# A change to a kernel

A Trainium2 kernel in Tile for eight cores. Each change is traced through the code before it is run; then its result is given, and at the end why.

## The inputs

From the reference program:

~~~python
D_MODEL = 1024
BATCH = 1
SEQ = 1024
DEPTH = 2
CHUNK = 64
Q_BLOCK = 128
N_MIXERS = 2
ATTN_HEADS = 8
ATTN_HEAD_DIM = D_MODEL // (2 * ATTN_HEADS)
ATTN_V_DIM = 2 * ATTN_HEAD_DIM
ROPE_THETA = 10000.0
LAMBDA_STD = 0.1
D_RNN = D_MODEL
RG_BLOCK = 256
RG_HEADS = D_RNN // RG_BLOCK
CONV_WIDTH = 4
RG_C = 8.0
D_FF = 4 * D_MODEL
NORM_EPS = 1e-6
SUBLN_EPS = 1e-5
kernel_name = "hybrid_diffattn_rglru_streaming"
_first_inputs = setup_float32
_narrow_inputs = setup_float32
~~~

The reference program's inputs, by name, type and shape, before any split over the cores:

~~~text
x: bfloat16 [1, 1024, 1024]
mix_norm_g: bfloat16 [2, 1024]
mlp_norm_g: bfloat16 [2, 1024]
attn_w_qkv: bfloat16 [1, 1024, 3072]
attn_w_o: bfloat16 [1, 1024, 1024]
attn_lq1: bfloat16 [1, 64]
attn_lk1: bfloat16 [1, 64]
attn_lq2: bfloat16 [1, 64]
attn_lk2: bfloat16 [1, 64]
attn_subln_g: bfloat16 [1, 128]
rec_w_x: bfloat16 [1, 1024, 1024]
rec_w_y: bfloat16 [1, 1024, 1024]
rec_conv_w: bfloat16 [1, 4, 1024]
rec_conv_b: bfloat16 [1, 1024]
rec_w_a: bfloat16 [1, 4, 256, 256]
rec_b_a: bfloat16 [1, 1024]
rec_w_i: bfloat16 [1, 4, 256, 256]
rec_b_i: bfloat16 [1, 1024]
rec_lambda: bfloat16 [1, 1024]
rec_w_o: bfloat16 [1, 1024, 1024]
mlp_w1: bfloat16 [2, 1024, 4096]
mlp_w2: bfloat16 [2, 4096, 1024]
final_norm_g: bfloat16 [1024]
~~~

## The kernel

This version passes the check below. Lines that stand in the diff are not repeated here, as marked.

~~~python
from contextlib import ExitStack
import numpy as np
import ml_dtypes
import concourse.bass as bass
from concourse import mybir
BF = mybir.dt.bfloat16
F32 = mybir.dt.float32
ACT = mybir.ActivationFunctionType
ALU = mybir.AluOpType
AX = mybir.AxisListType
GROUP = [list(range(8))]
CORES = ("core_a", "core_b", "hbm")
PAIR = ("core_a", "core_b")
BIG = -1.0e30
def input_shard_spec():
    return {
        "rec_w_x": (None, None, PAIR),
        "rec_w_y": (None, None, CORES),
        "rec_conv_w": (None, None, PAIR),
        "rec_conv_b": (None, PAIR),
        "rec_w_a": (None, PAIR, None, "hbm"),
        "rec_w_i": (None, PAIR, None, "hbm"),
        "rec_b_a": (None, CORES),
        "rec_b_i": (None, CORES),
        "rec_lambda": (None, CORES),
        "mlp_w1": (None, None, CORES),
        "mlp_w2": (None, CORES, None),
    }
def _tables():
    d = 64
    inv = 1.0 / (10000.0 ** (np.arange(0, d, 2, dtype=np.float32) / d))
    ang = np.arange(1024, dtype=np.float32)[None, :] * inv[:, None].astype(np.float32)
    cos = np.tile(np.cos(ang), (4, 1))
    sin = np.tile(np.sin(ang), (4, 1))
    ident = np.eye(128, dtype=np.float32)
    rot = np.zeros((128, 128), np.float32)
    for c in (0, 64):
        for j in range(32):
            rot[c + 32 + j, c + j] = -1.0
            rot[c + j, c + 32 + j] = 1.0
    tab = np.concatenate([cos, sin, ident, rot], axis=1).astype(ml_dtypes.bfloat16)
    low = (np.arange(1024) % 128) < 64
    rows = np.zeros((4, 1024), np.float32)
    rows[1] = np.where(low, BIG, 0.0)
    rows[2] = 1.0
    rows[3] = np.where(low, 0.0, 1.0)
    return tab, rows.astype(ml_dtypes.bfloat16)
def kernel(tc, ins, outs):
    nc = tc.nc
    out = outs[0]
    tab_np, rows_np = _tables()
    tab_d = nc.inline_tensor(tab_np, name="ctab")
# ... lines 53 to 149 stand in the diff
        nc.vector.reduce_sum(ls[:, 0:2], lp[:], axis=AX.X)
        nc.scalar.activation(ls[:, 0:2], ls[:, 0:2], ACT.Exp)
        nc.vector.tensor_sub(ls[:, 2:3], ls[:, 1:2], ls[:, 0:1])
        nc.vector.tensor_scalar_add(ls[:, 3:4], ls[:, 2:3], -0.2)
        ps = psb("ps_lam")
# ... lines 155 to 160 stand in the diff
        nc.vector.tensor_tensor(sp[:, 1:2], L, sp[:, 0:1], ALU.min)
        nc.scalar.activation(sp[:, 2:3], sp[:, 1:2], ACT.Exp)
        nc.vector.tensor_scalar_add(sp[:, 3:4], sp[:, 2:3], 1.0)
        nc.scalar.activation(sp[:, 4:5], sp[:, 3:4], ACT.Ln)
        nc.vector.tensor_scalar_add(sp[:, 5:6], sp[:, 3:4], -1.0)
        nc.vector.tensor_sub(sp[:, 5:6], sp[:, 2:3], sp[:, 5:6])
        nc.vector.reciprocal(sp[:, 6:7], sp[:, 3:4])
        nc.vector.tensor_mul(sp[:, 5:6], sp[:, 5:6], sp[:, 6:7])
# ... lines 169 to 452 stand in the diff
~~~

## The check

Each version is built for the chip and then run in the instruction-level simulator with its race detector on. The run must end, and the outputs must be finite and agree with the reference within bounds. A version can fail by a data race, a semaphore race, a deadlock, NaN or inf, wrong values, a read of memory that it has not written, or a refusal by the build. The simulator fills memory that was never written with NaN and refuses most reads of bytes that still belong to an earlier tile. Tile gives a tile its slot at its first write; tiles of one tag take their slots in the order in which the code first writes them, while other ready work may be reordered; a deadlock over slots is found when the kernel is built.

## Change 1, to the kernel above

~~~diff
--- before.py
+++ after.py
@@ -53,97 +53,300 @@
     rows_d = nc.inline_tensor(rows_np, name="crows")
     with (
         tc.sbuf_pool(name="w", bufs=1) as wp,
-        tc.sbuf_pool(name="big", bufs=3) as bp,
         tc.sbuf_pool(name="tmp", bufs=2) as tp,
-        tc.psum_pool(name="pa", bufs=3) as pa,
-        tc.psum_pool(name="pb", bufs=2) as pb,
-        ExitStack() as att_stack,
+        tc.psum_pool(name="pa", bufs=2) as pa,
+        tc.psum_pool(name="pb", bufs=4) as pb,
+        ExitStack() as stack,
     ):
-        ap = att_stack.enter_context(tc.sbuf_pool(name="att", bufs=1))
+        ap = stack.enter_context(tc.sbuf_pool(name="att", bufs=1))
         def psa(name):
             return pa.tile([128, 1024], F32, name=name, tag="A")
         def psb(name, dtype=F32):
             return pb.tile([128, 512 if dtype == F32 else 1024], dtype, name=name, tag="B")
-        def big(name):
-            return bp.tile([128, 8, 1024], BF, name=name, tag="big")
-        pid = nc.sync.partition_id()
-        x_sb = big("x_sb")
-        for t in range(8):
-            nc.sync.dma_start(out=x_sb[:, t, :], in_=ins["x"][0, 128 * t:128 * t + 128, :])
-        vec = wp.tile([64, 128], BF, name="vec")
-        nc.gpsimd.memset(vec[:], 0.0)
-        nc.scalar.dma_start(out=vec[0:16, :], in_=ins["mix_norm_g"].rearrange("l (a p) -> (l a) p", p=128))
-        nc.scalar.dma_start(out=vec[16:32, :], in_=ins["mlp_norm_g"].rearrange("l (a p) -> (l a) p", p=128))
-        tab = ap.tile([128, 2048], BF, name="tab")
         idr = wp.tile([128, 256], BF, name="idr")
         nc.scalar.dma_start(out=idr[:], in_=tab_d[:, 2048:2304])
-        cosT, sinT = tab[:, 0:1024], tab[:, 1024:2048]
         ident, rotm = idr[:, 0:128], idr[:, 128:256]
+        vecA = wp.tile([16, 128], BF, name="vecA")
+        nc.scalar.dma_start(out=vecA[:], in_=ins["mix_norm_g"].rearrange("l (a p) -> (l a) p", p=128))
+        xt = []
+        def load_x(t):
+            xx = ap.tile([128, 1024], BF, name=f"x{t}", tag="x", bufs=4)
+            nc.sync.dma_start(out=xx[:], in_=ins["x"][0, 128 * t:128 * t + 128, :])
+            xt.append(xx)
+        for t in range(4):
+            load_x(t)
+        pid = nc.sync.partition_id()
         wqkv = ap.tile([128, 8, 3, 128], BF, name="wqkv")
-        for j in range(3):
+        for j in (1, 0, 2):
             nc.sync.dma_start(
                 out=wqkv[:, :, j, :],
                 in_=ins["attn_w_qkv"][0, :, bass.ds(pid * 128 + j * 1024, 128)].rearrange("(a p) f -> p a f", p=128),
             )
+        tab = ap.tile([128, 2048], BF, name="tab")
         nc.scalar.dma_start(out=tab[:], in_=tab_d[:, 0:2048])
-        mine = (pid % 2) * 128
-        oth = 128 - mine
-        for k, o in enumerate((mine, oth)):
-            nc.sync.dma_start(out=vec[32 + k:33 + k, :], in_=ins["rec_conv_b"][0:1, bass.ds(o, 128)])
-            nc.sync.dma_start(out=vec[34 + 4 * k:38 + 4 * k, :], in_=ins["rec_conv_w"][0, :, bass.ds(o, 128)])
-        nc.scalar.dma_start(out=vec[42:43, :], in_=ins["rec_b_a"][0:1, :])
-        nc.scalar.dma_start(out=vec[43:44, :], in_=ins["rec_b_i"][0:1, :])
-        nc.scalar.dma_start(out=vec[44:45, :], in_=ins["rec_lambda"][0:1, :])
-        nc.scalar.dma_start(out=vec[45:46, :], in_=ins["attn_subln_g"][0:1, :])
+        cosT, sinT = tab[:, 0:1024], tab[:, 1024:2048]
         qa = [ap.tile([66, 1024], BF, name=f"qa{c}") for c in range(2)]
         ka = [ap.tile([66, 1024], BF, name=f"ka{c}") for c in range(2)]
         for c in range(2):
             nc.scalar.dma_start(out=qa[c][64:66, :], in_=rows_d[0:2, :])
             nc.scalar.dma_start(out=ka[c][64:66, :], in_=rows_d[2:4, :])
+        for t in range(4, 8):
+            load_x(t)
+        xown = wp.tile([128, 1024], BF, name="xown")
+        for hf in range(2):
+            nc.sync.dma_start(out=xown[64 * hf:64 * hf + 64, :], in_=ins["x"][0, bass.ds(pid * 64 + 512 * hf, 64), :])
         lqk = wp.tile([1, 4, 64], BF, name="lqk")
         for j, n in enumerate(("attn_lq1", "attn_lk1", "attn_lq2", "attn_lk2")):
             nc.scalar.dma_start(out=lqk[:, j, :], in_=ins[n][0:1, :])
-        xown = wp.tile([128, 1024], BF, name="xown")
-        nc.sync.dma_start(out=xown[:], in_=ins["x"][0, bass.ds(pid * 128, 128), :])
+        vec = wp.tile([64, 128], BF, name="vec")
+        nc.vector.memset(vec[:], 0.0)
+        mine = (pid % 2) * 128
+        oth = 128 - mine
+        nc.sync.dma_start(out=vec[0:16, :], in_=ins["mlp_norm_g"].rearrange("l (a p) -> (l a) p", p=128))
+        nc.sync.dma_start(out=vec[16:24, :], in_=ins["final_norm_g"].rearrange("(a p) -> a p", p=128))
+        nc.sync.dma_start(out=vec[45:46, :], in_=ins["attn_subln_g"][0:1, :])
         wo = wp.tile([128, 8, 1024], BF, name="wo", tag="wo")
         nc.sync.dma_start(out=wo[:], in_=ins["attn_w_o"][0].rearrange("(a p) f -> p a f", p=128))
-        w1 = [wp.tile([128, 8, 512], BF, name=f"w1_{l}") for l in range(2)]
-        w2 = [wp.tile([128, 4, 1024], BF, name=f"w2_{l}") for l in range(2)]
+        w1 = [wp.tile([128, 8, 512], BF, name="w1_0"), None]
+        w2 = [wp.tile([128, 4, 1024], BF, name="w2_0"), None]
+        nc.sync.dma_start(out=w1[0][:], in_=ins["mlp_w1"][0].rearrange("(a p) f -> p a f", p=128))
+        nc.sync.dma_start(out=w2[0][:], in_=ins["mlp_w2"][0].rearrange("(a p) f -> p a f", p=128))
+        for k, o in enumerate((mine, oth)):
+            nc.sync.dma_start(out=vec[32 + k:33 + k, :], in_=ins["rec_conv_b"][0:1, bass.ds(o, 128)])
+            nc.sync.dma_start(out=vec[34 + 4 * k:38 + 4 * k, :], in_=ins["rec_conv_w"][0, :, bass.ds(o, 128)])
+        nc.sync.dma_start(out=vec[42:43, :], in_=ins["rec_b_a"][0:1, :])
+        nc.sync.dma_start(out=vec[43:44, :], in_=ins["rec_b_i"][0:1, :])
+        nc.sync.dma_start(out=vec[44:45, :], in_=ins["rec_lambda"][0:1, :])
         wx = wp.tile([128, 8, 2, 128], BF, name="wx")
         wy = wp.tile([128, 8, 128], BF, name="wy")
         wai = wp.tile([128, 2, 2, 128], BF, name="wai")
-        nc.sync.dma_start(out=w1[0][:], in_=ins["mlp_w1"][0].rearrange("(a p) f -> p a f", p=128))
-        nc.sync.dma_start(out=w2[0][:], in_=ins["mlp_w2"][0].rearrange("(a p) f -> p a f", p=128))
+        nc.sync.dma_start(out=wy[:], in_=ins["rec_w_y"][0].rearrange("(a p) f -> p a f", p=128))
         for k, o in enumerate((mine, oth)):
             nc.sync.dma_start(
                 out=wx[:, :, k, :], in_=ins["rec_w_x"][0, :, bass.ds(o, 128)].rearrange("(a p) f -> p a f", p=128)
             )
             nc.sync.dma_start(out=wai[:, 0, k, :], in_=ins["rec_w_a"][0, 0, bass.ds(o, 128), :])
             nc.sync.dma_start(out=wai[:, 1, k, :], in_=ins["rec_w_i"][0, 0, bass.ds(o, 128), :])
-        nc.sync.dma_start(out=wy[:], in_=ins["rec_w_y"][0].rearrange("(a p) f -> p a f", p=128))
-        nc.sync.dma_start(out=w1[1][:], in_=ins["mlp_w1"][1].rearrange("(a p) f -> p a f", p=128))
-        nc.sync.dma_start(out=w2[1][:], in_=ins["mlp_w2"][1].rearrange("(a p) f -> p a f", p=128))
-        gfin = wp.tile([128, 1024], BF, name="gfin")
-        nc.sync.dma_start(out=gfin[:], in_=ins["final_norm_g"][:].unsqueeze(0).broadcast_to([128, 1024]))
-        mhalf = wp.tile([128, 8], F32, name="mhalf")
+        mhalf = wp.tile([128, 1], F32, name="mhalf")
         nc.gpsimd.memset(mhalf[:], -0.5)
+        epsn = wp.tile([128, 1], F32, name="epsn")
+        nc.gpsimd.memset(epsn[:], 1e-6)
         ones1 = wp.tile([1, 128], F32, name="ones1")
         nc.gpsimd.memset(ones1[:], 1.0)
+        onesm = wp.tile([128, 128], BF, name="onesm")
+        nc.gpsimd.memset(onesm[:], 1.0)
         nm = ap.tile([128, 8, 2, 65], BF, name="nm")
         nc.gpsimd.memset(nm[:], 0.0)
         va = ap.tile([128, 8, 130], BF, name="va")
         nc.gpsimd.memset(va[:], 1.0)
-        ps = psb("ps_vec", BF)
-        nc.tensor.transpose(ps[:, 0:64], vec[:], ident[0:64, 0:64])
-        gT = wp.tile([128, 64], F32, name="gT")
-        nc.vector.tensor_copy(gT[:], ps[:, 0:64])
+        nc.scalar.preload_act_table_set("natural_log_exp_and_others")
+        ps = psb("ps_vecA", BF)
+        nc.tensor.transpose(ps[:, 0:16], vecA[:], ident[0:16, 0:16])
+        gA = wp.tile([128, 16], F32, name="gA")
+        nc.vector.tensor_copy(gA[:], ps[:, 0:16])
+        def bc(ap_, n):
+            return ap_.unsqueeze(2).broadcast_to([128, 8, n])
+        def v8(t):
+            return t.rearrange("p (a f) -> p a f", a=8)
         def rstd_of(ss, n, eps, name):
-            k = ss.shape[1]
-            v = tp.tile([128, k], F32, name=name + "_v", tag=f"rv{k}")
+            v = tp.tile([128, 1], F32, name=name + "_v", tag="rv", bufs=4)
             nc.gpsimd.tensor_scalar(v[:], ss, 1.0 / n, eps, ALU.mult, ALU.add)
-            r = tp.tile([128, k], F32, name=name, tag=f"rr{k}", bufs=4)
-            nc.gpsimd.tensor_tensor(r[:], v[:], mhalf[:, 0:k], ALU.pow)
+            r = tp.tile([128, 1], F32, name=name, tag="rr", bufs=4)
+            nc.gpsimd.tensor_tensor(r[:], v[:], mhalf[:], ALU.pow)
             return r
+        hT = ap.tile([128, 8, 1024], BF, name="hT0")
+        def norm_rows(t):
+            ss = tp.tile([128, 1], F32, name="ss", tag="ss", bufs=4)
+            sq = ap.tile([128, 1024], BF, name="sq", tag="sq", bufs=2)
+            if t % 2 == 0:
+                nc.scalar.activation(sq[:], xt[t][:], ACT.Square, accum_out=ss[:])
+            else:
+                nc.vector.scalar_tensor_tensor(
+                    sq[:], xt[t][:], 1.0, xt[t][:], ALU.mult, ALU.mult, accum_out=ss[:]
+                )
+            r = rstd_of(ss[:], 1024.0, 1e-6, "r0")
+            h = ap.tile([128, 1024], BF, name="h", tag="h", bufs=2)
+            nc.vector.tensor_scalar(h[:], xt[t][:], r[:], None, ALU.mult)
+            ps = psb("ps_t", BF)
+            for a in range(8):
+                nc.tensor.transpose(ps[:, 128 * a:128 * a + 128], h[:, 128 * a:128 * a + 128], ident)
+            dst = hT[:, :, 128 * t:128 * t + 128]
+            if t % 2 == 0:
+                nc.vector.tensor_copy(dst, v8(ps[:]))
+            else:
+                nc.scalar.copy(dst, v8(ps[:]))
+        def qkv(hf):
+            tok = slice(512 * hf, 512 * hf + 512)
+            for j, dst in ((1, ka), (0, qa)):
+                ps = psb("ps_q")
+                for a in range(8):
+                    nc.tensor.matmul(ps[:], lhsT=wqkv[:, a, j, :], rhs=hT[:, a, tok], start=a == 0, stop=a == 7)
+                q = ap.tile([128, 512], BF, name="q", tag="q", bufs=2)
+                nc.scalar.copy(q[:], ps[:])
+                pr = psb("ps_r")
+                nc.tensor.matmul(pr[:], lhsT=rotm, rhs=q[:], start=True, stop=True)
+                qc = ap.tile([128, 512], BF, name="qc", tag="qc", bufs=2)
+                nc.vector.tensor_mul(qc[:], q[:], cosT[:, tok])
+                qs = ap.tile([128, 512], BF, name="qs", tag="qs", bufs=2)
+                nc.vector.tensor_mul(qs[:], pr[:], sinT[:, tok])
+                for c in range(2):
+                    nc.vector.tensor_add(dst[c][0:64, tok], qc[64 * c:64 * c + 64, :], qs[64 * c:64 * c + 64, :])
+            for t in range(4 * hf, 4 * hf + 4):
+                ps = psb("ps_v")
+                for a in range(8):
+                    nc.tensor.matmul(
+                        ps[:, 0:128], lhsT=hT[:, a, 128 * t:128 * t + 128], rhs=wqkv[:, a, 2, :],
+                        start=a == 0, stop=a == 7,
+                    )
+                nc.scalar.copy(va[:, t, 0:128], ps[:, 0:128])
+        pT = [[ap.tile([128, 1024 - 128 * t], BF, name=f"pT{t}_{c}") for c in range(2)] for t in range(8)]
+        osend = [wp.tile([128, 512], BF, name=f"osend{i}") for i in range(2)]
+        orecv = [wp.tile([128, 8, 64], BF, name=f"orecv{i}") for i in range(2)]
+        def mmf(o, l, r):
+            nc.tensor.matmul(o, lhsT=l, rhs=r, start=True, stop=True, skip_group_check=True)
+        def attention(hf, nlam, gsub):
+            tok = slice(512 * hf, 512 * hf + 512)
+            for t in range(4 * hf, 4 * hf + 4):
+                nk = 128 * t + 128
+                qs_ = slice(128 * t, 128 * t + 128)
+                for c in range(2):
+                    ps = psa("ps_s")
+                    for n0 in range(0, 128 * t, 512):
+                        n1 = min(n0 + 512, 128 * t)
+                        mmf(ps[:, n0:n1], qa[c][0:64, qs_], ka[c][0:64, n0:n1])
+                    mmf(ps[:, 128 * t:nk], qa[c][0:66, qs_], ka[c][0:66, 128 * t:nk])
+                    nc.vector.tensor_reduce(nm[:, t, c, 64:65], ps[:, 0:nk], axis=AX.X, op=ALU.max, negate=True)
+            for c in range(2):
+                ps = psb("ps_m")
+                for t in range(4):
+                    mmf(ps[0:65, 128 * t:128 * t + 128], nm[:, 4 * hf + t, c, :], ident)
+                nc.vector.tensor_copy(qa[c][64:65, tok], ps[64:65, :])
+            for t in range(4 * hf + 4):
+                lo = max(512 * hf, 128 * t)
+                hi = 512 * hf + 512
+                for c in range(2):
+                    ps = psa("ps_st")
+                    ks = slice(128 * t, 128 * t + 128)
+                    if lo == 128 * t:
+                        mmf(ps[:, 0:128], ka[c][0:66, ks], qa[c][0:66, lo:lo + 128])
+                        if hi > lo + 128:
+                            mmf(ps[:, 128:hi - lo], ka[c][0:65, ks], qa[c][0:65, lo + 128:hi])
+                    else:
+                        mmf(ps[:, 0:512], ka[c][0:65, ks], qa[c][0:65, lo:hi])
+                    nc.scalar.activation(
+                        pT[t][c][:, lo - 128 * t:hi - 128 * t], ps[:, 0:hi - lo], ACT.Exp, scale=0.125
+                    )
+            for t in range(4 * hf, 4 * hf + 4):
+                ps = psb("ps_o")
+                for c in range(2):
+                    for k in range(t + 1):
+                        nc.tensor.matmul(
+                            ps[:, 256 * c:256 * c + 129], lhsT=pT[k][c][:, 128 * (t - k):128 * (t - k) + 128],
+                            rhs=va[:, k, 0:129], start=k == 0, stop=k == t, skip_group_check=True,
+                        )
+                po = ps[:].rearrange("p (c f) -> p c f", c=2)
+                rl = tp.tile([128, 2], F32, name="rl", tag="rl")
+                nc.vector.reciprocal(rl[:], po[:, :, 128])
+                nc.vector.tensor_mul(rl[:, 1:2], rl[:, 1:2], nlam[:])
+                o1 = tp.tile([128, 128], F32, name="o1", tag="o1")
+                nc.scalar.activation(o1[:], po[:, 0, 0:128], ACT.Copy, scale=rl[:, 0:1])
+                o = tp.tile([128, 128], F32, name="o", tag="o")
+                nc.vector.scalar_tensor_tensor(o[:], po[:, 1, 0:128], rl[:, 1:2], o1[:], ALU.mult, ALU.add)
+                ss = tp.tile([128, 1], F32, name="sso", tag="ss", bufs=4)
+                sq = tp.tile([128, 128], F32, name="sqo", tag="sqo")
+                nc.vector.scalar_tensor_tensor(sq[:], o[:], 1.0, o[:], ALU.mult, ALU.mult, accum_out=ss[:])
+                r = rstd_of(ss[:], 128.0, 1e-5, "ro")
+                on = tp.tile([128, 128], BF, name="on", tag="on")
+                nc.vector.tensor_scalar(on[:], o[:], r[:], None, ALU.mult)
+                pt = psb("ps_ot", BF)
+                nc.tensor.transpose(pt[:, 0:128], on[:], ident)
+                tl = t - 4 * hf
+                nc.vector.tensor_scalar(osend[hf][:, 128 * tl:128 * tl + 128], pt[:, 0:128], gsub, None, ALU.mult)
+        ag = [wp.tile([128, 8, 512], BF, name=f"ag{i}") for i in range(2)]
+        send = [wp.tile([128, 2, 8, 256], BF, name=f"send{i}") for i in range(2)]
+        recv = [wp.tile([128, 2, 8, 256], BF, name=f"recv{i}") for i in range(2)]
+        def a2a(hf, dst, src):
+            with tc.collective(replica_groups=GROUP, shared_outs=[dst], sems=1, stream=f"s{hf}") as cc:
+                inc = cc.remote_dma_broadcast_einops(dst, src, remote_sem=cc.sems[0], rearrange="R p (S f) -> S p R f")
+                cc.wait_inc(cc.sems[0], inc, acquire=[dst])
+        def allgather(hf, dst, src):
+            with tc.collective(replica_groups=GROUP, shared_outs=[dst], sems=1, stream=f"s{hf}") as cc:
+                inc = cc.remote_dma_broadcast_einops(dst, src, remote_sem=cc.sems[0], repeat="R p f -> S p R f")
+                cc.wait_inc(cc.sems[0], inc, acquire=[dst])
+        def out_proj(hf, src, w, resid):
+            ps = psb("ps_op")
+            for d in range(8):
+                for k in range(8):
+                    nc.tensor.matmul(
+                        ps[:, 64 * d:64 * d + 64], lhsT=w[:, k, 128 * d:128 * d + 128], rhs=src[:, k, :],
+                        start=k == 0, stop=k == 7, skip_group_check=True,
+                    )
+            x1 = tp.tile([128, 512], F32, name="xr", tag=f"xr{hf}", bufs=2)
+            nc.vector.tensor_add(x1[:], ps[:], resid)
+            return x1
+        def reduce_sum(hf, resid):
+            x2 = tp.tile([128, 512], F32, name="xr", tag=f"xr{hf}", bufs=2)
+            ps = psb("ps_sum")
+            for n in range(2):
+                c = slice(256 * n, 256 * n + 256)
+                for k in range(8):
+                    nc.tensor.matmul(ps[:, c], lhsT=ident, rhs=recv[hf][:, n, k, :], start=k == 0, stop=k == 7,
+                                     skip_group_check=True)
+                nc.vector.tensor_add(x2[:, c], ps[:, c], resid[:, c])
+            return x2
+        def norm(x1, g, dst):
+            sq = tp.tile([128, 512], BF, name="sqn", tag="sqn")
+            ps = psb("ps_ss")
+            for n in range(2):
+                c = slice(256 * n, 256 * n + 256)
+                nc.scalar.activation(sq[:, c], x1[:, c], ACT.Square)
+                for a in range(4 * n, 4 * n + 4):
+                    nc.tensor.matmul(ps[:, 0:64], lhsT=onesm[:], rhs=sq[:, 64 * a:64 * a + 64], start=a == 0, stop=a == 7)
+            xg = tp.tile([128, 512], F32, name="xg", tag="xg")
+            nc.vector.tensor_mul(v8(xg[:]), v8(x1[:]), bc(g, 64))
+            rs = tp.tile([128, 64], F32, name="rs", tag="rs")
+            nc.scalar.activation(rs[:], ps[:, 0:64], ACT.Ln, scale=1.0 / 1024.0, bias=epsn[:])
+            nc.scalar.activation(rs[:], rs[:], ACT.Exp, scale=-0.5)
+            nc.vector.tensor_mul(v8(dst), v8(xg[:]), rs[:].unsqueeze(1).broadcast_to([128, 8, 64]))
+        def norm_gather(hf, x1, g):
+            hs = tp.tile([128, 512], BF, name="hs", tag=f"hs{hf}", bufs=1)
+            norm(x1, g, hs[:])
+            allgather(hf, ag[hf][:], hs[:])
+        def hview(hf, a):
+            return ag[hf][:, :, 64 * a:64 * a + 64]
+        def mlp(l, hf):
+            ff = tp.tile([128, 4, 512], BF, name="ff", tag="ff", bufs=2)
+            for m in range(4):
+                ps = psb("ps_f")
+                for a in range(8):
+                    nc.tensor.matmul(ps[:], lhsT=w1[l][:, a, 128 * m:128 * m + 128], rhs=hview(hf, a),
+                                     start=a == 0, stop=a == 7)
+                rl = tp.tile([128, 512], BF, name="relu", tag="relu")
+                nc.scalar.activation(rl[:], ps[:], ACT.Relu)
+                nc.vector.tensor_mul(ff[:, m, :], rl[:], rl[:])
+            with tc.collective(replica_groups=GROUP, shared_outs=[recv[hf][:]], sems=2, stream=f"s{hf}") as cc:
+                for n in range(2):
+                    for d in range(4):
+                        ps = psb("ps_2")
+                        for k in range(4):
+                            nc.tensor.matmul(
+                                ps[:], lhsT=w2[l][:, k, 512 * n + 128 * d:512 * n + 128 * d + 128], rhs=ff[:, k, :],
+                                start=k == 0, stop=k == 3,
+                            )
+                        dst = send[hf][:, n, :, 64 * d:64 * d + 64]
+                        if d % 2 == 0:
+                            nc.vector.tensor_copy(dst, v8(ps[:]))
+                        else:
+                            nc.scalar.copy(dst, v8(ps[:]))
+                    inc = cc.remote_dma_broadcast_einops(
+                        recv[hf][:, n], send[hf][:, n], remote_sem=cc.sems[n], rearrange="R p S f -> S p R f"
+                    )
+                    cc.wait_inc(cc.sems[n], inc, acquire=[recv[hf][:, n]])
+        for t in range(4):
+            norm_rows(t)
+        for a in range(8):
+            nc.vector.tensor_scalar(wqkv[:, a, :, :], wqkv[:, a, :, :], gA[:, a:a + 1], None, ALU.mult)
+        qkv(0)
         lp = wp.tile([1, 2, 64], F32, name="lp")
         ls = wp.tile([1, 4], F32, name="ls")
         nc.vector.tensor_mul(lp[:], lqk[:, 0:4:2, :], lqk[:, 1:4:2, :])
@@ -155,6 +358,43 @@
         nc.tensor.matmul(ps[:, 0:1], lhsT=ones1[:], rhs=ls[:, 3:4], start=True, stop=True)
         nlam = wp.tile([128, 1], F32, name="nlam")
         nc.vector.tensor_copy(nlam[:], ps[:, 0:1])
+        ps = psb("ps_vec", BF)
+        nc.tensor.transpose(ps[:, 0:64], vec[:], ident[0:64, 0:64])
+        gT = wp.tile([128, 64], F32, name="gT")
+        nc.vector.tensor_copy(gT[:], ps[:, 0:64])
+        gsub = wp.tile([128, 1], F32, name="gsub")
+        nc.vector.tensor_scalar_mul(gsub[:], gT[:, 45:46], 0.8)
+        attention(0, nlam, gsub[:])
+        a2a(0, orecv[0][:], osend[0][:])
+        for t in range(4, 8):
+            norm_rows(t)
+        qkv(1)
+        xT = wp.tile([128, 2, 8, 64], F32, name="xT")
+        ps = psb("ps_x", BF)
+        for a in range(8):
+            nc.tensor.transpose(ps[:, 128 * a:128 * a + 128], xown[:, 128 * a:128 * a + 128], ident)
+        for hf in range(2):
+            nc.vector.tensor_copy(xT[:, hf], v8(ps[:])[:, :, 64 * hf:64 * hf + 64])
+        xr = [xT[:, hf].rearrange("p a f -> p (a f)") for hf in range(2)]
+        g_mlp = [gT[:, 0:8], gT[:, 8:16]]
+        def chain(hf, src, w, g):
+            x1 = out_proj(hf, src, w, xr[hf])
+            norm_gather(hf, x1, g)
+            xr[hf] = x1[:]
+        chain(0, orecv[0], wo, g_mlp[0])
+        attention(1, nlam, gsub[:])
+        a2a(1, orecv[1][:], osend[1][:])
+        stack.close()
+        lt = stack.enter_context(tc.sbuf_pool(name="late", bufs=1, reuse_waits="tile"))
+        w1[1] = lt.tile([128, 8, 512], BF, name="w1_1")
+        w2[1] = lt.tile([128, 4, 1024], BF, name="w2_1")
+        nc.sync.dma_start(out=w1[1][:], in_=ins["mlp_w1"][1].rearrange("(a p) f -> p a f", p=128))
+        nc.sync.dma_start(out=w2[1][:], in_=ins["mlp_w2"][1].rearrange("(a p) f -> p a f", p=128))
+        mlp(0, 0)
+        chain(1, orecv[1], wo, g_mlp[0])
+        rwo = wp.tile([128, 8, 1024], BF, name="rwo", tag="wo")
+        nc.sync.dma_start(out=rwo[:], in_=ins["rec_w_o"][0].rearrange("(a p) f -> p a f", p=128))
+        mlp(0, 1)
         sp = wp.tile([128, 8], F32, name="sp")
         L = gT[:, 44:45]
         nc.vector.tensor_scalar(sp[:, 0:1], L, -1.0, None, ALU.mult)
@@ -169,284 +409,84 @@
         nc.vector.tensor_add(sp[:, 4:5], sp[:, 4:5], sp[:, 5:6])
         nc.vector.tensor_scalar_max(sp[:, 0:1], sp[:, 0:1], 0.0)
         nc.vector.tensor_add(sp[:, 0:1], sp[:, 0:1], sp[:, 4:5])
-        sp2 = wp.tile([128, 3], F32, name="sp2")
-        nc.vector.tensor_scalar_mul(sp2[:, 0:1], sp[:, 0:1], 2.0)
+        sp2 = wp.tile([128, 4], F32, name="sp2")
+        nc.vector.tensor_scalar_mul(sp2[:, 0:1], sp[:, 0:1], 4.0)
         nc.vector.tensor_scalar_mul(sp2[:, 1:3], gT[:, 42:44], 0.5)
-        gsub = wp.tile([128, 1], F32, name="gsub")
-        nc.vector.tensor_scalar_mul(gsub[:], gT[:, 45:46], 0.8)
-        for a in range(8):
-            nc.gpsimd.tensor_scalar(
-                wqkv[:, a, :, :], wqkv[:, a, :, :], gT[:, a:a + 1], None, ALU.mult
-            )
-        def fold(w, base):
-            for a in range(8):
-                nc.gpsimd.tensor_scalar(w[:, a], w[:, a], gT[:, base + a:base + a + 1], None, ALU.mult)
-        hT = big("hT0")
-        for t in range(8):
-            ss = tp.tile([128, 1], F32, name="ss", tag="ss", bufs=3)
-            sq = tp.tile([128, 1024], BF, name="sq", tag="sq")
-            if t % 2 == 0:
-                nc.scalar.activation(sq[:], x_sb[:, t, :], ACT.Square, accum_out=ss[:])
-            else:
-                nc.vector.scalar_tensor_tensor(
-                    sq[:], x_sb[:, t, :], 1.0, x_sb[:, t, :], ALU.mult, ALU.mult, accum_out=ss[:]
-                )
-            r = rstd_of(ss[:], 1024.0, 1e-6, "r0")
-            h = tp.tile([128, 1024], BF, name="h", tag="h")
-            nc.vector.tensor_scalar(h[:], x_sb[:, t, :], r[:], None, ALU.mult)
-            ps = psb("ps_t", BF)
-            for a in range(8):
-                nc.tensor.transpose(ps[:, 128 * a:128 * a + 128], h[:, 128 * a:128 * a + 128], ident)
-            dst = hT[:, :, 128 * t:128 * t + 128]
-            src = ps[:].rearrange("p (a f) -> p a f", a=8)
-            if t % 2 == 0:
-                nc.vector.tensor_copy(dst, src)
-            else:
-                nc.scalar.copy(dst, src)
-        for hf in range(2):
-            tok = slice(512 * hf, 512 * hf + 512)
-            for j, dst in ((1, ka), (0, qa)):
-                ps = psb("ps_q")
-                for a in range(8):
-                    nc.tensor.matmul(ps[:], lhsT=wqkv[:, a, j, :], rhs=hT[:, a, tok], start=a == 0, stop=a == 7)
-                q = tp.tile([128, 512], BF, name="q", tag="q")
-                nc.scalar.copy(q[:], ps[:])
-                pr = psb("ps_r")
-                nc.tensor.matmul(pr[:], lhsT=rotm, rhs=q[:], start=True, stop=True)
-                qc = tp.tile([128, 512], BF, name="qc", tag="qc")
-                nc.vector.tensor_mul(qc[:], q[:], cosT[:, tok])
-                qs = tp.tile([128, 512], BF, name="qs", tag="qs")
-                nc.vector.tensor_mul(qs[:], pr[:], sinT[:, tok])
-                for c in range(2):
-                    nc.vector.tensor_add(
-                        dst[c][0:64, tok], qc[64 * c:64 * c + 64, :], qs[64 * c:64 * c + 64, :]
-                    )
-            for t in range(4 * hf, 4 * hf + 4):
-                ps = psb("ps_v")
-                for a in range(8):
-                    nc.tensor.matmul(
-                        ps[:, 0:128], lhsT=hT[:, a, 128 * t:128 * t + 128], rhs=wqkv[:, a, 2, :],
-                        start=a == 0, stop=a == 7,
-                    )
-                nc.scalar.copy(va[:, t, 0:128], ps[:, 0:128])
-        pT = [[ap.tile([128, 1024 - 128 * t], BF, name=f"pT{t}_{c}") for c in range(2)] for t in range(8)]
-        osend = wp.tile([128, 8, 128], BF, name="osend")
-        orecv = wp.tile([128, 8, 128], BF, name="orecv")
-        for hf in range(2):
-            tok = slice(512 * hf, 512 * hf + 512)
-            for t in range(4 * hf, 4 * hf + 4):
-                nk = 128 * t + 128
-                qs_ = slice(128 * t, 128 * t + 128)
-                for c in range(2):
-                    ps = psa("ps_s")
-                    for n0 in range(0, 128 * t, 512):
-                        n1 = min(n0 + 512, 128 * t)
-                        nc.tensor.matmul(ps[:, n0:n1], lhsT=qa[c][0:64, qs_], rhs=ka[c][0:64, n0:n1],
-                                         start=True, stop=True, skip_group_check=True)
-                    nc.tensor.matmul(ps[:, 128 * t:nk], lhsT=qa[c][0:66, qs_], rhs=ka[c][0:66, 128 * t:nk],
-                                     start=True, stop=True, skip_group_check=True)
-                    nc.vector.tensor_reduce(nm[:, t, c, 64:65], ps[:, 0:nk], axis=AX.X, op=ALU.max, negate=True)
-            for c in range(2):
-                ps = psb("ps_m")
-                for t in range(4):
-                    nc.tensor.matmul(ps[0:65, 128 * t:128 * t + 128], lhsT=nm[:, 4 * hf + t, c, :], rhs=ident,
-                                     start=True, stop=True, skip_group_check=True)
-                nc.vector.tensor_copy(qa[c][64:65, tok], ps[64:65, :])
-            for t in range(4 * hf + 4):
-                lo = max(512 * hf, 128 * t)
-                hi = 512 * hf + 512
-                for c in range(2):
-                    ps = psa("ps_st")
-                    ks = slice(128 * t, 128 * t + 128)
-                    if lo == 128 * t:
-                        nc.tensor.matmul(ps[:, 0:128], lhsT=ka[c][0:66, ks], rhs=qa[c][0:66, lo:lo + 128],
-                                         start=True, stop=True, skip_group_check=True)
-                        if hi > lo + 128:
-                            nc.tensor.matmul(ps[:, 128:hi - lo], lhsT=ka[c][0:65, ks], rhs=qa[c][0:65, lo + 128:hi],
-                                             start=True, stop=True, skip_group_check=True)
-                    else:
-                        nc.tensor.matmul(ps[:, 0:512], lhsT=ka[c][0:65, ks], rhs=qa[c][0:65, lo:hi],
-                                         start=True, stop=True, skip_group_check=True)
-                    nc.scalar.activation(pT[t][c][:, lo - 128 * t:hi - 128 * t], ps[:, 0:hi - lo], ACT.Exp, scale=0.125)
-            for t in range(4 * hf, 4 * hf + 4):
-                ps = psa("ps_o")
-                for c in range(2):
-                    for k in range(t + 1):
-                        nc.tensor.matmul(
-                            ps[:, 512 * c:512 * c + 129], lhsT=pT[k][c][:, 128 * (t - k):128 * (t - k) + 128],
-                            rhs=va[:, k, 0:129], start=k == 0, stop=k == t, skip_group_check=True,
-                        )
-                po = ps[:].rearrange("p (c f) -> p c f", c=2)
-                rl = tp.tile([128, 2], F32, name="rl", tag="rl")
-                nc.vector.reciprocal(rl[:], po[:, :, 128])
-                nc.vector.tensor_mul(rl[:, 1:2], rl[:, 1:2], nlam[:])
-                o1 = tp.tile([128, 128], F32, name="o1", tag="o1")
-                nc.scalar.activation(o1[:], po[:, 0, 0:128], ACT.Copy, scale=rl[:, 0:1])
-                o = tp.tile([128, 128], F32, name="o", tag="o")
-                nc.vector.scalar_tensor_tensor(o[:], po[:, 1, 0:128], rl[:, 1:2], o1[:], ALU.mult, ALU.add)
-                ss = tp.tile([128, 1], F32, name="sso", tag="ss", bufs=3)
-                sq = tp.tile([128, 128], F32, name="sqo", tag="sqo")
-                nc.vector.scalar_tensor_tensor(sq[:], o[:], 1.0, o[:], ALU.mult, ALU.mult, accum_out=ss[:])
-                r = rstd_of(ss[:], 128.0, 1e-5, "ro")
-                on = tp.tile([128, 128], BF, name="on", tag="on")
-                nc.vector.tensor_scalar(on[:], o[:], r[:], None, ALU.mult)
-                pt = psb("ps_ot", BF)
-                nc.tensor.transpose(pt[:, 0:128], on[:], ident)
-                nc.vector.tensor_scalar(osend[:, t, :], pt[:, 0:128], gsub[:], None, ALU.mult)
-        for l in range(1):
-            fold(w1[0], 16)
-            fold(wx, 8)
-            fold(wy, 8)
-            fold(w1[1], 24)
-        def a2a(dst, src):
-            with tc.collective(replica_groups=GROUP, shared_outs=[dst], sems=1) as cc:
-                inc = cc.remote_dma_broadcast_einops(dst, src, remote_sem=cc.sems[0], rearrange="R p S f -> S p R f")
-                cc.wait_inc(cc.sems[0], inc, acquire=[dst])
-        def allgather(dst, src):
-            with tc.collective(replica_groups=GROUP, shared_outs=[dst], sems=1) as cc:
-                inc = cc.remote_dma_broadcast_einops(dst, src, remote_sem=cc.sems[0], repeat="R p f -> S p R f")
-                cc.wait_inc(cc.sems[0], inc, acquire=[dst])
-        def out_proj(src, w, resid, name):
-            ps = psa("ps_op")
-            for n in range(2):
-                for k in range(8):
-                    nc.tensor.matmul(ps[:, 512 * n:512 * n + 512], lhsT=src[:, k, :], rhs=w[:, k, 512 * n:512 * n + 512],
-                                     start=k == 0, stop=k == 7)
-            x1 = tp.tile([128, 1024], F32, name=name, tag="xres")
-            nc.vector.tensor_add(x1[:], ps[:], resid)
-            return x1
-        def norm(x1, dst):
-            ss = tp.tile([128, 1], F32, name="ssn", tag="ss", bufs=3)
-            sq = tp.tile([128, 1024], BF, name="sqn", tag="sq")
-            nc.scalar.activation(sq[:], x1[:], ACT.Square, accum_out=ss[:])
-            r = rstd_of(ss[:], 1024.0, 1e-6, "rn")
-            nc.vector.tensor_scalar(dst, x1[:], r[:], None, ALU.mult)
-            return r
-        def norm_gather(x1, name):
-            h = tp.tile([128, 1024], BF, name="h_own", tag="h")
-            norm(x1, h[:])
-            ps = psb("ps_ht", BF)
-            for a in range(8):
-                nc.tensor.transpose(ps[:, 128 * a:128 * a + 128], h[:, 128 * a:128 * a + 128], ident)
-            hs = tp.tile([128, 1024], BF, name="hs", tag="hs", bufs=1)
-            nc.vector.tensor_copy(hs[:, 0:512], ps[:, 0:512])
-            nc.scalar.copy(hs[:, 512:1024], ps[:, 512:1024])
-            dst = big(name)
-            allgather(dst[:], hs[:])
-            return dst
-        def hview(hg, a, n):
-            return hg[:, 4 * n:4 * n + 4, 128 * a:128 * a + 128]
-        def mlp(l, hg, x1):
-            ff = tp.tile([128, 4, 1024], BF, name=f"ff{l}", tag="ff", bufs=1)
-            for m in range(4):
-                ps = psa("ps_f")
-                for n in range(2):
-                    for a in range(8):
-                        nc.tensor.matmul(
-                            ps[:, 512 * n:512 * n + 512], lhsT=w1[l][:, a, 128 * m:128 * m + 128], rhs=hview(hg, a, n),
-                            start=a == 0, stop=a == 7,
-                        )
-                rl = tp.tile([128, 1024], BF, name="relu", tag="relu")
-                nc.scalar.activation(rl[:], ps[:], ACT.Relu)
-                nc.vector.tensor_mul(ff[:, m, :], rl[:], rl[:])
-            send = bp.tile([128, 2, 8, 512], BF, name=f"send{l}", tag="big")
-            recv = bp.tile([128, 2, 8, 512], BF, name=f"recv{l}", tag="big")
-            x2 = tp.tile([128, 1024], F32, name=f"x2_{l}", tag="xres")
-            with tc.collective(replica_groups=GROUP, shared_outs=[recv[:]], sems=2) as cc:
-                for n in range(2):
-                    for t in range(8):
-                        ps = psb("ps_2")
-                        for k in range(4):
-                            nc.tensor.matmul(
-                                ps[:], lhsT=ff[:, k, 128 * t:128 * t + 128], rhs=w2[l][:, k, 512 * n:512 * n + 512],
-                                start=k == 0, stop=k == 3,
-                            )
-                        if t % 2 == 0:
-                            nc.vector.tensor_copy(send[:, n, t, :], ps[:])
-                        else:
-                            nc.scalar.copy(send[:, n, t, :], ps[:])
-                    inc = cc.remote_dma_broadcast_einops(
-                        recv[:, n], send[:, n], remote_sem=cc.sems[n], rearrange="R p S f -> S p R f"
-                    )
-                    cc.wait_inc(cc.sems[n], inc, acquire=[recv[:, n]])
-            for n in range(2):
-                ps = psb("ps_sum")
-                for k in range(8):
-                    nc.tensor.matmul(ps[:], lhsT=ident, rhs=recv[:, n, k, :], start=k == 0, stop=k == 7)
-                nc.vector.tensor_add(x2[:, 512 * n:512 * n + 512], ps[:], x1[:, 512 * n:512 * n + 512])
-            return x2
-        a2a(orecv[:], osend[:])
-        x1 = out_proj(orecv, wo, xown[:], "x1_0")
-        rwo = wp.tile([128, 8, 1024], BF, name="rwo", tag="wo")
-        nc.sync.dma_start(out=rwo[:], in_=ins["rec_w_o"][0].rearrange("(a p) f -> p a f", p=128))
-        hg = norm_gather(x1, "hg0")
-        x2 = mlp(0, hg, x1)
-        att_stack.close()
-        rp = att_stack.enter_context(tc.sbuf_pool(name="rec", bufs=1, reuse_waits="tile"))
-        hg = norm_gather(x2, "hg1")
-        dcv = rp.tile([128, 2, 4, 128], BF, name="dcv")
+        nc.vector.tensor_scalar_mul(sp2[:, 3:4], sp[:, 0:1], -4.0)
+        dcv = lt.tile([128, 2, 4, 128], BF, name="dcv")
         for k in range(2):
             for j in range(4):
-                nc.gpsimd.tensor_scalar(dcv[:, k, j, :], ident, gT[:, 34 + 4 * k + j:35 + 4 * k + j], None, ALU.mult)
-        xw = rp.tile([128, 2, 1028], BF, name="xw")
-        nc.gpsimd.memset(xw[:, :, 0:4], 0.0)
-        xb = rp.tile([128, 2, 1024], BF, name="xb")
-        ps = psa("ps_y")
-        for n in range(2):
+                nc.vector.tensor_scalar(dcv[:, k, j, :], ident, gT[:, 34 + 4 * k + j:35 + 4 * k + j], None, ALU.mult)
+        xw = lt.tile([128, 2, 1028], BF, name="xw")
+        nc.vector.memset(xw[:, :, 0:4], 0.0)
+        rsend = [lt.tile([128, 512], BF, name=f"rsend{i}") for i in range(2)]
+        rrecv = [lt.tile([128, 8, 64], BF, name=f"rrecv{i}") for i in range(2)]
+        hsq = [lt.tile([128, 512], F32, name=f"hsq{i}") for i in range(2)]
+        def recurrent(hf):
+            xb = lt.tile([128, 2, 512], BF, name="xb", tag="xb", bufs=2)
+            for k in range(2):
+                ps = psb("ps_x")
+                for a in range(8):
+                    nc.tensor.matmul(ps[:], lhsT=wx[:, a, k, :], rhs=hview(hf, a), start=a == 0, stop=a == 7)
+                nc.scalar.copy(xw[:, k, 4 + 512 * hf:516 + 512 * hf], ps[:])
+            for k in range(2):
+                ps = psb("ps_c")
+                for j in range(4):
+                    nc.tensor.matmul(ps[:], lhsT=dcv[:, k, j, :], rhs=xw[:, k, 512 * hf + j + 1:512 * hf + j + 513],
+                                     start=j == 0, stop=j == 3)
+                nc.vector.tensor_scalar(xb[:, k, :], ps[:], gT[:, 32 + k:33 + k], None, ALU.add)
+            th = []
+            for g in range(2):
+                ps = psb("ps_g")
+                for k in range(2):
+                    nc.tensor.matmul(ps[:], lhsT=wai[:, g, k, :], rhs=xb[:, k, :], start=k == 0, stop=k == 1)
+                tg = lt.tile([128, 512], F32, name=f"tg{g}", tag=f"tg{g}", bufs=2)
+                nc.scalar.activation(tg[:], ps[:], ACT.Tanh, scale=0.5, bias=sp2[:, 1 + g:2 + g])
+                th.append(tg)
+            T = lt.tile([128, 512], F32, name="T", tag="T", bufs=2)
+            nc.scalar.activation(T[:], th[0][:], ACT.Tanh, scale=sp2[:, 0:1], bias=sp2[:, 0:1])
+            ps = psb("ps_y")
             for a in range(8):
-                nc.tensor.matmul(ps[:, 512 * n:512 * n + 512], lhsT=wy[:, a, :], rhs=hview(hg, a, n),
-                                 start=a == 0, stop=a == 7)
-        gel = rp.tile([128, 1024], BF, name="gel")
-        nc.scalar.activation(gel[:], ps[:], ACT.Gelu_apprx_tanh)
-        for k in range(2):
-            ps = psa("ps_x")
+                nc.tensor.matmul(ps[:], lhsT=wy[:, a, :], rhs=hview(hf, a), start=a == 0, stop=a == 7)
+            gel = lt.tile([128, 512], BF, name="gel", tag="gel", bufs=2)
+            nc.scalar.activation(gel[:], ps[:], ACT.Gelu_apprx_tanh)
+            av = lt.tile([128, 512], F32, name="av", tag="av", bufs=2)
+            nc.scalar.activation(av[:], th[0][:], ACT.Exp, scale=sp2[:, 3:4], bias=sp2[:, 3:4])
+            a2 = lt.tile([128, 512], F32, name="a2", tag="a2", bufs=2)
+            nc.vector.tensor_mul(a2[:], av[:], av[:])
+            nc.vector.scalar_tensor_tensor(a2[:], a2[:], 1.0, T[:], ALU.add, ALU.mult)
+            nc.scalar.activation(a2[:], a2[:], ACT.Ln)
+            nc.scalar.activation(a2[:], a2[:], ACT.Exp, scale=0.5)
+            ix = th[1]
+            nc.vector.scalar_tensor_tensor(ix[:], th[1][:], 1.0, xb[:, 0, :], ALU.add, ALU.mult)
+            nc.vector.scalar_tensor_tensor(ix[:], ix[:], 0.5, a2[:], ALU.mult, ALU.mult)
+            init = 0.0 if hf == 0 else hsq[0][:, 511:512]
+            nc.vector.tensor_tensor_scan(hsq[hf][:], av[:], ix[:], init, ALU.mult, ALU.add)
+            nc.vector.tensor_mul(rsend[hf][:], hsq[hf][:], gel[:])
+            a2a(hf, rrecv[hf][:], rsend[hf][:])
+        def fold_back(hf):
+            x2 = reduce_sum(hf, xr[hf])
+            xr[hf] = x2[:]
+            return x2
+        for hf in range(2):
+            norm_gather(hf, fold_back(hf), gA[:, 8:16])
+            recurrent(hf)
+        for hf in range(2):
+            chain(hf, rrecv[hf], rwo, g_mlp[1])
+            mlp(1, hf)
+        for hf in range(2):
+            x4 = fold_back(hf)
+            yb = tp.tile([128, 512], BF, name="yb", tag=f"hs{hf}", bufs=1)
+            norm(x4, gT[:, 16:24], yb[:])
+            ps = psb("ps_yt", BF)
+            for a in range(8):
+                r0 = 64 * (a // 4)
+                nc.tensor.transpose(ps[r0:r0 + 64, 128 * (a % 4):128 * (a % 4) + 128], yb[:, 64 * a:64 * a + 64], ident)
+            yt = lt.tile([128, 512], BF, name="yt", tag=f"yt{hf}")
+            nc.vector.tensor_copy(yt[:], ps[:, 0:512])
+            allgather(hf, ag[hf][:], yt[:])
             for n in range(2):
-                for a in range(8):
-                    nc.tensor.matmul(ps[:, 512 * n:512 * n + 512], lhsT=wx[:, a, k, :], rhs=hview(hg, a, n),
-                                     start=a == 0, stop=a == 7)
-            nc.scalar.copy(xw[:, k, 4:1028], ps[:])
-            ps = psa("ps_c")
-            for n in range(2):
-                for j in range(4):
-                    nc.tensor.matmul(ps[:, 512 * n:512 * n + 512], lhsT=dcv[:, k, j, :],
-                                     rhs=xw[:, k, 512 * n + j + 1:512 * n + j + 513], start=j == 0, stop=j == 3)
-            nc.vector.tensor_scalar(xb[:, k, :], ps[:], gT[:, 32 + k:33 + k], None, ALU.add)
-        th = []
-        for g in range(2):
-            ps = psa("ps_g")
-            for n in range(2):
-                for k in range(2):
-                    nc.tensor.matmul(ps[:, 512 * n:512 * n + 512], lhsT=wai[:, g, k, :],
-                                     rhs=xb[:, k, 512 * n:512 * n + 512], start=k == 0, stop=k == 1)
-            tg = rp.tile([128, 1024], F32, name=f"tg{g}")
-            nc.scalar.activation(tg[:], ps[:], ACT.Tanh, scale=0.5, bias=sp2[:, 1 + g:2 + g])
-            th.append(tg)
-        u1 = th[0]
-        nc.scalar.activation(u1[:], th[0][:], ACT.Tanh, scale=sp2[:, 0:1], bias=sp2[:, 0:1])
-        su = rp.tile([128, 1024], F32, name="su")
-        nc.scalar.activation(su[:], u1[:], ACT.Sqrt)
-        rw = rp.tile([128, 1024], F32, name="rw")
-        nc.vector.tensor_scalar_add(rw[:], u1[:], 1.0)
-        nc.vector.reciprocal(rw[:], rw[:])
-        av = rp.tile([128, 1024], F32, name="av")
-        nc.vector.tensor_scalar(av[:], rw[:], 2.0, -1.0, ALU.mult, ALU.add)
-        ix = th[1]
-        nc.vector.scalar_tensor_tensor(ix[:], th[1][:], 1.0, xb[:, 0, :], ALU.add, ALU.mult)
-        nc.vector.tensor_mul(su[:], su[:], rw[:])
-        nc.vector.tensor_mul(ix[:], ix[:], su[:])
-        hsq = rp.tile([128, 1024], F32, name="hsq")
-        nc.vector.tensor_tensor_scan(hsq[:], av[:], ix[:], 0.0, ALU.mult, ALU.add)
-        rsend = rp.tile([128, 8, 128], BF, name="rsend")
-        rrecv = rp.tile([128, 8, 128], BF, name="rrecv")
-        nc.vector.tensor_mul(rsend[:].rearrange("p a f -> p (a f)"), hsq[:], gel[:])
-        a2a(rrecv[:], rsend[:])
-        x3 = out_proj(rrecv, rwo, x2[:], "x1_1")
-        hg = norm_gather(x3, "hg2")
-        x4 = mlp(1, hg, x3)
-        yf = rp.tile([128, 1024], F32, name="yf", tag="yfx", bufs=1)
-        norm(x4, yf[:])
-        yb = tp.tile([128, 1024], BF, name="yb", tag="hs", bufs=1)
-        nc.vector.tensor_mul(yb[:], yf[:], gfin[:])
-        og = big("og")
-        allgather(og[:], yb[:])
-        nc.sync.dma_start(out=out[0].rearrange("(r p) f -> p r f", p=128), in_=og[:])
+                nc.sync.dma_start(
+                    out=out[0, 512 * hf:512 * hf + 512, 512 * n:512 * n + 512].rearrange("(r p) f -> p r f", p=64),
+                    in_=ag[hf][64 * n:64 * n + 64, :, :],
+                )
~~~

### Trace

1. Hunks in order.
 - Pools: `big` goes; `pa` has 2 bufs, `pb` 4; `att` and later `late` share `stack`.
 - Loads: x becomes four-slot tiles of tag `x`; `vecA`/`gA` split off; `xown` is two 64-row blocks; `w1[1]`, `w2[1]` move to `late`.
 - Helpers `qkv`, `attention`, `a2a`, `allgather`, `out_proj`, `reduce_sum`, `norm`, `mlp` work per 512-token half, `norm_rows` per 128-row tile, with fixed `ag`, `send`, `recv`, `osend`, `orecv`.
 - Main line: two interleaved halves with collective streams `s0`, `s1`.
 - Second hunk: `gT`, `gsub`, `xT`, the chains, `late` and `rwo`.
 - Third hunk: `sp2`, `recurrent`, the tail and the output DMAs.

2. PSUM. `psa` is 4096 B, two banks, times 2 gives 4. `psb` is 2048 B in F32 (512×4) or BF (1024×2), one bank, times 4 gives 4. The sum is 8 of 8 banks. Widest use in `ps_o`: `256 * c + 129` ends at 385, inside 512.

3. Do the groups in one bank clear each other? In `out_proj`, group d finishes k=0..7 before d+1 starts, so d+1's start clears bits only of finished columns; the data stays. `ps_o` runs c=0 to `stop=k == t` before c=1. `reduce_sum` closes n=0 first. In `norm`, `start=a == 0, stop=a == 7` spans both n as one group. Finished sums survive.

4. Does the x ring jam? x0..x3 take the four slots; `load_x(4)` needs x0 released. x0's readers are in `norm_rows(0)`, which needs only x0, `ident` (loaded on the scalar queue), `mhalf` and pool slots. None waits for x4 or for a later sync load. `norm_rows(4..7)` come after the loads. The ring turns.

5. Token layout. `xown` rows 64hf..64hf+63 hold tokens pid·64+512hf. `osend[hf]` column 128·tl+i is token 512hf+128tl+i, and `(S f)` with f=64 sends block S to core S: the same tokens. `xT[:, hf]` copies columns 64hf of each 128-block, feature 128a+p. `out_proj` writes columns 64d for feature 128d+p, so the residual lines up.

6. MLP. `hview(hf, a)` is [128, 8, 64], 512 tokens core-major. `ps_2` has 128 features by 512 tokens; `send[hf][:, n, :, 64d:64d+64]` takes [128, 8, 64]. After exchange, `recv[hf][:, n, k, :]` is 256 wide, feature block 4n+d, matching `c = slice(256 * n, 256 * n + 256)`. The sum runs over the 8 senders.

7. Gains. `vec` rows 0..15 hold mlp_norm_g, 16..23 final_norm_g, 45 the subln gain. `g_mlp` reads columns 0:8 and 8:16, the tail 16:24, `gA[:, 8:16]` layer 1 of mix_norm. With `norm` multiplying by g, the removed `fold` calls on w1, wx and wy are replaced; wqkv is scaled by `gA` before `qkv(0)`. Rows 24..31 are zeroed by the memset before the transpose.

8. Recurrence. With s = softplus, `sp2[:, 3:4]` = −4s gives av = exp(−4s(1+th)). T = tanh(4s(1+th)), and (1+a²)·tanh(y) with a² = exp(−2y) is 1−a². Ln then Exp at 0.5 is its square root. Could Ln meet zero? Only if th reaches −1 exactly, needing a gate near −17. The second scan starts from `hsq[0][:, 511:512]`. The conv for half 1 reads `xw` from 513 to 1027; columns up to 515 were written by half 0.

9. Slot reuse. `xr0` goes x1, x2, x3, x4 over two slots; x3 needs x1 gone, whose last read is x2's `resid`. `hs0` is sent before `yb` replaces it. `rwo` takes `wo`'s slot after `chain(1, ...)`. No tile of `att` is named after `stack.close()`: `xT`, `orecv`, `ag` are in `wp`.

10. Do overwrites of `ag[hf]` reach a core still reading? Each write goes through `tc.collective(... shared_outs=[dst])`, naming the destination, with `acquire=[dst]` on the wait. The separate streams' internals are not printed; no fault can be drawn from them.

11. Tail. `r0 = 64 * (a // 4)` places [64, 128] transposes at partitions 0 or 64 and columns 128(a%4); feature 512n+128(a%4)+p matches the output slice, and `(r p)` with p=64 gives row 64r+p.

12. Space with `att` open, bytes per partition, tiny tiles padded to 32.
 - `wp`: idr 512, vecA 256, xown 2048, lqk 512, vec 256, wo 16384, w1_0+w2_0 16384, wx 4096, wy 2048, wai 1024, mhalf+epsn 64, ones1 512, onesm 256, gA 64, osend 2048, orecv 2048, ag 16384, send 16384, recv 16384, lp 512, ls+nlam+gsub 96, gT 256, xT 4096, sp+sp2 64: 102688.
 - `tmp`: rv, rr, ss 384; rl 64; o1, o, sqo 3072; on 512; xr0+xr1 8192; sqn 2048; xg 4096; rs 512; hs0+hs1 2048; ff 8192; relu 2048: 31168.
 - `att`: x 8192, wqkv 6144, tab 4096, qa+ka 8192, nm 2080, va 2080, hT 16384, sq 4096, h 4096, q+qc+qs 6144, pT 4608·2·2 = 18432: 79936.
 Sum 213792. The Trainium skill gives 224 KiB active less 16 KiB of descriptor scratch, about 208 KiB, 212992. The excess is 800 bytes. Without padding about 528 go, leaving 213264, still 272 over.

13. Could `late` be worse? w1_1 and w2_1 16384, dcv 2048, xw 4112, rsend+rrecv 4096, hsq 4096, xb 4096, tg0+tg1 8192, T 4096, gel 2048, av 4096, a2 4096, yt 2048: about 59 KB, below `att`. The peak is with `att`.

14. Could `ff` and `relu`, 10240 bytes, miss the peak? They are first written in `mlp(0, 0)`, after `stack.close()`. If the pool `tmp`, open throughout, holds room for every tag, they count; if room were taken only at first write, the peak would be at most near 203.5 KB and fit. `tmp` stays open around `att`, and the first reading is the plainer.

15. Weighing: layout, arithmetic, slots and PSUM all close. The one open place is the SBUF total with `att`, 800 bytes above the stated room, met at build before anything runs. The forecast is a refusal for space, with real doubt because the margin is tiny and rests on `ff` being reserved during attention.

Verdict before the run: the build refuses it (chance of passing: 46 in 100).

### Result

The version was refused by the build.

~~~text
ValueError: Not enough space for pool "att" with 78.0625 kb per partition, max_allocated=0 in MemoryType.SB. There was 77.125 kb per partition left
Pool allocated at kernel.py:72
~~~

## Trying a fix

Step 12 found it: its 79936 bytes for `att` are the message's 78.0625 kb. With `w` and `tmp` reserved whole, 77.125 kb (78976 bytes) remains, so 960 bytes are missing. One slot of `sqn` in `tmp` holds 1024, and its tile dies inside `norm`.

~~~diff
--- before.py
+++ after.py
@@ -296,5 +296,5 @@
             return x2
         def norm(x1, g, dst):
-            sq = tp.tile([128, 512], BF, name="sqn", tag="sqn")
+            sq = tp.tile([128, 512], BF, name="sqn", tag="sqn", bufs=1)
             ps = psb("ps_ss")
             for n in range(2):
~~~

`tmp` shrinks by 1024 bytes, so `att` has 80000 for its 79936, with 64 to spare; `late` is smaller. The next `norm` waits only for the previous one's matmuls on `sq`, which need nothing later, so one slot cannot jam. The remaining doubt is a fault that the refusal hid: the ring of tag `x`, whose fifth load precedes the readers of the first, the two collective streams, or the Ln of the new recurrence. Chance of passing: 66 in 100.

The patched version passed the check.

The run confirms that one `sqn` slot makes room for `att` and that nothing hidden behind the refusal fails the check. The patched version was not run on a chip. The patch cures the fault for the check; it gives up only the second `sqn` buffer, so one `norm` can no longer fill `sq` while the previous one's matmuls still read it. `ff` and `relu`, unused before `stack.close()`, could instead move to `late`; that was not tried.

## Why change 1 failed

The message and the sums give the rule: a pool must fit whole, every slot of every tag, beside the pools open around it, tags first written later included. The kernel before the change passed the build with x, `hT0` and the later exchange buffers sharing the three slots of `big`; the change keeps `ag`, `send` and `recv` apart in `w` while `att` holds x and `hT0`.

On a chip. The build refuses this version, so no program exists and nothing reaches a chip.

The trace in hindsight. Step 12 decided it. Its "The excess is 800 bytes", which step 15 repeats as "800 bytes above the stated room", is right against 212992 but short of what the build found. Its sums for `w` and `tmp` recount correctly, so the room is 160 bytes smaller than 212992 gives, which the printed lines do not explain. Step 14's doubt is settled: had `ff` and `relu` not been reserved, `att` would have fitted, so `tmp` holds space for all its tags from the start. Until the message, that was a guess between two readings. The patched version's pass supports in the simulator that the x ring of step 4 turns, that the PSUM of step 2 fits and that the layouts of steps 5, 6 and 11 line up.

To carry over. When a change reshapes pools near the SBUF limit, add every tag times its `bufs` for all pools open together, including tags first written later, and compare that with the room in bytes.
